# A change to a kernel

A Trainium2 kernel in raw Bass. Each change is traced through the code before it is run; then its result is given, and at the end why.

## The inputs

From the reference program:

~~~python
D_MODEL = 1024
BATCH = 1
SEQ = 512
DEPTH = 2
DEC_BATCH = 8
DEC_SEQ = 4
PAST_LEN = 512
PAGE_SIZE = 128
N_MIXERS = 2
N_ATTN_LAYERS = (DEPTH + 1) // 2
N_REC_LAYERS = DEPTH // 2
N_HEADS = 16
HEAD_DIM = D_MODEL // N_HEADS
KV_GROUPS = 2
HEADS_PER_GROUP = N_HEADS // KV_GROUPS
CMP_BLOCK = 32
CMP_STRIDE = 16
CMP_HIDDEN = 256
SEL_BLOCK = 64
SEL_TOPK = 16
WINDOW = 512
Q_BLOCK = 64
NSA_Q_COLS = N_HEADS * HEAD_DIM
NSA_KV_COLS = 6 * KV_GROUPS * HEAD_DIM
NSA_IN_COLS = NSA_Q_COLS + NSA_KV_COLS + 3 * N_HEADS
ATTN_SCALE = HEAD_DIM ** -0.5
FORCE_SCORE = 1e6
NEG_INF = -1e30
D_RNN = D_MODEL
RG_BLOCKS = 4
RG_BLOCK_DIM = D_RNN // RG_BLOCKS
RG_CONV = 4
RG_C = 8.0
D_FF = 3 * D_MODEL
FFN_CONV = 3
D_PLE = 256
ALPHA = (2 * DEPTH) ** 0.25
BETA = (8 * DEPTH) ** -0.25
LN_EPS = 1e-5
kernel_name = 'nsa_rglru_convffn_hybrid_step'
~~~

The reference program's inputs, by name, type and shape:

~~~text
x_prompt: float32 [1, 512, 1024]
x_sample: float32 [8, 4, 1024]
cache_nsa_kv: float32 [1, 40, 128, 4, 2, 64]
cache_nsa_win: float32 [1, 8, 512, 2, 2, 64]
state_rglru_h: float32 [1, 8, 1024]
state_rglru_conv: float32 [1, 8, 3, 1024]
state_ffn_conv: float32 [2, 8, 2, 6144]
page_table: int32 [8, 4]
p_prompt: float32 [2, 1, 512, 256]
p_sample: float32 [2, 8, 4, 256]
nsa_w_in: float32 [1, 1024, 1840]
nsa_w_out: float32 [1, 1024, 1024]
nsa_cmp_pe: float32 [1, 2, 32, 64]
nsa_cmp_w1: float32 [1, 2, 32, 64, 256]
nsa_cmp_b1: float32 [1, 2, 256]
nsa_cmp_w2: float32 [1, 2, 256, 64]
rg_w_in: float32 [1, 1024, 2048]
rg_conv_w: float32 [1, 4, 1024]
rg_conv_b: float32 [1, 1024]
rg_gate_a_w: float32 [1, 4, 256, 256]
rg_gate_a_b: float32 [1, 1024]
rg_gate_x_w: float32 [1, 4, 256, 256]
rg_gate_x_b: float32 [1, 1024]
rg_lambda: float32 [1, 1024]
rg_w_out: float32 [1, 1024, 1024]
ffn_w_up: float32 [2, 1024, 6144]
ffn_conv_w: float32 [2, 3, 6144]
ffn_conv_b: float32 [2, 6144]
ffn_w_down: float32 [2, 3072, 1024]
ln_mix_g: float32 [2, 1024]
ln_mix_b: float32 [2, 1024]
ln_ffn_g: float32 [2, 1024]
ln_ffn_b: float32 [2, 1024]
ple_w_proj: float32 [2, 256, 1024]
ple_w_gate: float32 [2, 1024, 1024]
~~~

## The kernel

This version passes the check below. Parts that the changes do not touch are left out, as marked.

~~~python
from contextlib import ExitStack
import numpy as np
import concourse.bass as bass
from concourse import mybir
F32 = mybir.dt.float32
F32R = mybir.dt.float32r
BF16 = mybir.dt.bfloat16
I32 = mybir.dt.int32
ALU = mybir.AluOpType
ACT = mybir.ActivationFunctionType
AX_X = mybir.AxisListType.X
P = 128
D = 1024
KT = D // P
SEQ = 512
NB, NS = 8, 4
HALF = 272
HP = 256
TOK = 2 * HALF
DW = HALF + 2
EARLY = 4
HD = 64
NJ = 8
PAGES = 4
NC = 31
SCALE = HD ** -0.5
NEG = -1e30
ALPHA = 4 ** 0.25
EPS = 1e-5
FT = 24
THIRD = 8
CH = KT * P
OPW = 4624
# ... lines 34 to 40 stand in the diff
OPENS = ("p1", "p2", "p5")
SUM_BANKS = (((2, 3), (0, 1), (4, 5)), ((6, 7), (0, 1), (2, 3)))
INTO = {"p1": (0, 0), "p2": (0, 0), "p5": (1, 1), "p6": (0, 1), "p3": (0, 1), "p7": (1, 1), "p4": (1, 0)}
PIECE_OF = {"p1": "first", "p2": "first", "p3": "main", "p6": "main", "p5": "sums", "p7": "lower", "p4": "lower"}
def plan():
    first_piece, first_item, first_chunk = {}, {}, {}
    taker, pair, bank, last_user = [], [], [], []
    piece, load_after, slot_of, turn_of, load_order = [], [], [], [], []
    turns, slot_freed = [0] * 4, [None] * 4
    where, piece_at = {}, {}
    state = {"plain": 1}
    def chunk(slot):
        slot_of.append(slot)
        turns[slot] += 1
        turn_of.append(turns[slot])
        load_after.append(slot_freed[slot])
        return len(slot_of) - 1
    def new_piece(kind, at):
        piece.append((kind, at))
        last_user.append(None)
        return len(piece) - 1
    def next_slot():
        state["plain"] ^= 1
        return state["plain"]
    def item(who, p, its_banks, pieces):
        o = len(taker)
        taker.append(who)
        pair.append(p)
        bank.append(its_banks)
        for c in pieces:
            last_user[c] = o
        return o
    def plain(name, tiles, takers, chunks_of, pair_of=None):
        n_chunks = 1 + max(max(chunks_of(n)) for n in range(tiles))
        first_piece[name], first_item[name] = len(piece), len(taker)
        base = len(piece)
        for _ in range(n_chunks):
            slot = next_slot()
            c = chunk(slot)
            first_chunk.setdefault(name, c)
            load_order.append(c)
            slot_freed[slot] = new_piece("plain", c)
        for n in range(tiles):
            p = pair_of(n) if pair_of else len(taker) % 2
            item(takers(n), p, (2 * p, 2 * p + 1), [base + c for c in chunks_of(n)])
    def crossed(name):
        first_piece[name], first_item[name] = len(piece), len(taker)
        for d in range(2):
            slots = (2, 3, next_slot(), next_slot())
            c = [chunk(slot) for slot in slots]
            if d == 0:
                load_order[-2:-2] = c[0:2]
                load_order.extend(c[2:4])
            else:
                load_order.extend((c[0], c[2], c[1], c[3]))
            at = {}
            for kind, pairs in (("first", (0, 1)), ("sums", (None,)), ("main", (0, 1)), ("lower", (0, 1))):
                for q in pairs:
                    at[kind, q] = new_piece(kind, None if q is None else c[2 * q + (kind == "lower")])
                    if kind == "main":
                        slot_freed[slots[2 * q]] = at[kind, q]
                    elif kind == "lower":
                        slot_freed[slots[2 * q + 1]] = at[kind, q]
            for step, q in STEPS:
                kind = PIECE_OF[step]
                x = at[kind, None if kind == "sums" else q]
                piece_at[name, d, step, q] = x
                where[name, d, step, q] = item("dve", None, (SUM_BANKS[d][SUM_OF[step]][q],), [x])
    one = lambda n: [n]
    plain("w_in", 15, lambda n: "act", one)
    plain("cmp", 8, lambda n: "dve" if n % 2 else "act", one)
    plain("w_out", 8, lambda n: "dve", one)
    for layer in (0, 1):
        if layer == 1:
            plain("rec", 8, lambda n: "act", one, lambda n: n % 2)
            plain("rgate0", 8, lambda n: "act", lambda n: [n // 4], lambda n: (n + 2) % 4)
            plain("gbr0", 2, lambda n: "act", one, lambda n: n + 2)
            plain("rgate1", 8, lambda n: "act", lambda n: [n // 4], lambda n: n % 4)
            plain("gbr1", 6, lambda n: "act", one, lambda n: (n + 1) % 2)
            plain("rg_out", 8, lambda n: "dve", one, lambda n: (n + 1) % 2)
        for t in range(3):
            plain(f"up{layer}{t}", 16, lambda n: "act", one, lambda n: (1, 0, 2, 3)[n % 4])
            if t in CROSSED:
# ... lines 124 to 130 left out
    before = [sorted({x for b in bank[o] for x in [max((x for x in range(o) if b in bank[x]), default=None)] if x is not None})
              for o in range(len(bank))]
# ... lines 133 to 153 left out
def build(nc, a, outs):
    ctx = ExitStack()
    with ctx:
# ... lines 157 to 333 left out
        FIRST_BLOCK, CMP_BLOCK_AT = [], {}
        n_blocks = 0
        for u in range(64):
            FIRST_BLOCK.append(n_blocks)
            n_blocks += 1 if narrow(u) else 2
            if u in CMP_TRANS_AT:
                CMP_BLOCK_AT[CMP_TRANS_AT[u]] = n_blocks
                n_blocks += 1
        FIRST_BLOCK += [n_blocks + v for v in range(5)]
        FIRST_PART = [0]
        for u in range(64):
            FIRST_PART.append(FIRST_PART[-1] + (1 if narrow(u) else 2))
        FIRST_PART += [FIRST_PART[64] + v for v in range(1, 5)]
        def parts_of(u):
            return (None,) if narrow(u) else (0, 1)
        def part(u, r):
            return FIRST_PART[u] + (2 if r == 1 else 1)
        def shares_free(u, r):
            return FIRST_BLOCK[u] + (1 if narrow(u) or r == 0 else 2)
        def blocks_done(u):
            return FIRST_BLOCK[u] + (1 if narrow(u) else 2)
        def scores_of(u, r=None):
            w = P * (unit(u)[0] + 1)
            if narrow(u):
                both = PS[:, 2 * (u % 2), 0:2 * w].rearrange("p (r k) -> p r k", r=2)
            else:
                both = PS[:, 2 * (u % 2):2 * (u % 2) + 2, 0:w]
            return both if r is None else both[:, r, :]
        def cmp_pairs(c):
            return PS[:, 6:8, :] if c < 2 else PS[:, 1:4:2, :]
        def sums_of(n):
            gg = group(n)[2]
            return PS[64 * gg:64 * gg + 64, 6 + n % 2, :].rearrange("p (j t) -> p j t", j=4)
        def heads_of(x, n):
            i, j, gg = group(n)
            c0 = (i // 2) * HALF + P * (i % 2)
            return x[64 * gg:64 * gg + 64, j:j + 4, c0:c0 + P]
        def side_by_side(dst, u, r):
            at = dst[:, :, 0:unit(u)[0] + 1, (u % 4) * P:(u % 4 + 1) * P]
            return at if r is None else at[:, r]
        def block_of(u, r, m):
            w = P * (unit(u)[0] + 1)
            if r is None:
                return PS[:, 4 + m % 2, 0:2 * w].rearrange("p (r k t) -> p r k t", r=2, t=P)
            return PS[:, 4 + m % 2, 0:w].rearrange("p (k t) -> p k t", t=P)
        def blocks_of(u):
            return [(FIRST_BLOCK[u], None)] if narrow(u) else [(FIRST_BLOCK[u] + r, r) for r in range(2)]
        def small_scores(v):
            return PS[:, 4 + v % 2, 96 * (v // 2):96 * (v // 2) + 96]
        def fresh(pms, r, n=4):
            return pms[:, 160 * r:160 * r + n]
        def probs_t(v):
            return PS[0:96, 6 + v % 2, 0:384].rearrange("p (r q) -> p r q", r=3)
        def cached_sums(v):
            return PS[:, 6 + v % 2, 0:192].rearrange("p (r d) -> p r d", r=3)
        def sample_out(hb):
            return PS[:, hb, 0:P]
        def maxima(v):
            at = 208 + 24 * v
            return SMALL[:, at:at + 3], SMALL[:, at + 4:at + 6], SMALL[:, at + 8:at + 13], SMALL[:, at + 16:at + 19]
        class Chain:
            def __init__(self, eng, s):
                self.eng, self.s, self.n = eng, s, 0
            def did(self, ins):
                self.n += 1
                ins.then_inc(self.s, 1)
            def sync(self):
                self.eng.wait_ge(self.s, self.n)
        def wait_taken(eng, o):
            who, n = taken(o)
            eng.wait_ge(act_took if who == "act" else dve_took, n)
        def up_item(layer, m):
            return O0[f"up{layer}{m // 16}"] + m % 16
        def down_item(layer, t, n):
            return O0[f"down{layer}{t}"] + n
        def product_item(layer, t, d, step, q):
            return WHERE[f"down{layer}{t}", d, step, q]
        def product_piece(layer, t, d, step, q):
            return PIECE_AT[f"down{layer}{t}", d, step, q]
        def product_bank(o):
# ... lines 414 to 420 stand in the diff
            return FIRST_BLOCK[n]
        def at_phase(eng, n):
            eng.wait_ge(phase_end, 3 * n)
            if n == 1:
                eng.wait_ge(tr_done, 2)
            elif n == 2:
                eng.wait_ge(ot_done, 2)
            elif n == 3:
                eng.wait_ge(tile_done, O0["rec"])
        def landed(eng, c):
            eng.wait_ge(raw_landed[SLOT_OF[c]], 16 * TURN_OF[c])
        def nth(c):
            return sum(1 for kind, _ in PIECE[:c + 1] if kind == PIECE[c][0])
        def split_source(c):
            kind, at = PIECE[c]
            return SUMS if kind == "sums" else RAW_HOME[SLOT_OF[at]]
        def split_hi(act, c):
            kind, at = PIECE[c]
            s = c % SLOTS
            if kind in ("plain", "first"):
                landed(act, at)
            elif kind == "main":
                act.wait_ge(s4_summed, nth(c))
            elif kind == "sums":
                act.wait_ge(s1_summed, 2 * nth(c))
            else:
                act.wait_ge(s3_summed, nth(c))
            if c >= SLOTS:
                act.wait_ge(tile_done, LAST_USER[c - SLOTS] + 1)
            nc.scalar.activation(HI[:, s * CH:(s + 1) * CH], split_source(c), ACT.Copy).then_inc(hi_ready, 1)
        def split_lo(dve, c):
            s = c % SLOTS
            dve.wait_ge(hi_ready, c + 1)
            nc.vector.tensor_tensor(LO[:, s * CH:(s + 1) * CH], split_source(c),
                                    HI[:, s * CH:(s + 1) * CH].bitcast(F32), ALU.subtract).then_inc(lo_ready, 1)
        class Splits:
            def __init__(self, eng, fn):
                self.eng, self.fn, self.c, self.cap = eng, fn, 0, N_PIECES
            def after(self, o, more=0):
                self.upto(min((USED_UP[o] if o >= 0 else 0) + AHEAD + more, self.cap))
            def upto(self, c):
                while self.c < c:
                    if self.c < N_PIECES:
                        self.fn(self.eng, self.c)
                    self.c += 1
        block = ctx.enter_context(nc.Block())
        @block.sync
        def _(sp):
            W = a["w_stream"]
            def load(c):
                sp.dma_start(RAW_HOME[SLOT_OF[c]], W[c * P:(c + 1) * P, :]).then_inc(raw_landed[SLOT_OF[c]], 16)
            load(0)
            for i in range(4):
                cols = slice(2 * i * TOK, 2 * (i + 1) * TOK)
                sp.dma_start(X[:, cols], a["x"][:, cols]).then_inc(x_landed[i], 16)
            load(1)
            for c in LOAD_ORDER[RAWS:]:
                if LOAD_AFTER[c] is not None:
                    sp.wait_ge(lo_ready, LOAD_AFTER[c] + 1)
                if SLOT_OF[c] == 2:
                    sp.wait_ge(ev_ready, EARLY * (1 if c < CHUNK0["rec"] else 2))
                if c == CHUNK0["w_out"]:
                    sp.wait_ge(page_landed, 16)
                    sp.wait_ge(s_done, FIRST_PART[56])
                    for m in range(16):
                        pg = sp.value_load(PAGE[0:1, 16 + m:17 + m], min_val=0, max_val=a["cache_sel"].shape[0] // P - 1)
                        sp.dma_start(kept(1, 0)[:, m // PAGES, m % PAGES, :], a["cache_sel"][bass.ds(pg * P, P), :])\
                            .then_inc(cache_landed[1], 16)
                    sp.wait_ge(s_done, FIRST_PART[64])
                    for bb in range(4):
                        sp.dma_start(CACHE1[1][:, bb * 1024:(bb + 1) * 1024], a["cache_win"][4 + bb]).then_inc(win_landed, 16)
                load(c)
            def store(c0, c1):
                sp.dma_start(outs["y"][:, c0:c1], X[:, c0:c1]).then_inc(y_out, 16)
            for k in range(KT - 1):
                sp.wait_ge(y_ready, KT + k + 1)
                store(k * TOK, (k + 1) * TOK)
            sp.wait_ge(y_half, 1)
            store((KT - 1) * TOK, (KT - 1) * TOK + HALF)
            sp.wait_ge(y_ready, 2 * KT)
# ... lines 501 to 503 left out
        def _(pool):
# ... lines 505 to 591 left out
            def tail(layer, ph):
# ... lines 593 to 613 left out
                for t in range(3):
                    for n in range(16):
                        first_tap(t, n)
                    if t == CROSSED[-1]:
# ... lines 618 to 634 left out
        def _(act):
# ... lines 636 to 886 left out
            def tail(layer):
# ... lines 888 to 890 left out
                _, _, bh3, _ = OPERANDS[1 - layer]
                up0 = up_item(layer, 0)
                nb = 48 * layer
                def tap_source(m):
                    n, o = m % 16, up_item(layer, m)
                    e = EXT[:, (n % 4) * U:(n % 4 + 1) * U]
                    es = e[:, 2 + SEQ:U].rearrange("p (h b c) -> p h b c", h=2, b=4)
                    act.wait_ge(tile_done, o + 1)
                    act.wait_ge(ext_free, nb + 4 * layer + m + 1)
                    if m < EARLY:
                        act.wait_ge(ev_ready, EARLY * layer + m + 1)
                        src, bias = halves(EV[m % 2]), SMALL[:, 401 + 2 * m:402 + 2 * m]
                    else:
                        src, bias = banks(o), ZERO
                    s.activation(e[:, 2:2 + SEQ].rearrange("p (h t) -> p h t", h=2), src[:, :, 0:HP], ACT.Identity, bias=bias)\
                        .then_inc(act_chain, 1)
                    s.activation(es[:, :, :, 2:6], src[:, :, HP:HALF].rearrange("p h (b s) -> p h b s", b=4),
                                 ACT.Identity, bias=bias).then_inc(act_took, 1)
                def gelu(p):
                    n = 2 * (p % 8)
                    act.wait_ge(ext_free, EXT0[layer] + 2 * p + 1)
                    act.wait_ge(prod_done, PROD0[layer] + p)
                    s.activation(G1[:, 0:UO], CV[:, (n % 4) * U:(n % 4) * U + UO], ACT.Gelu_apprx_tanh).then_inc(gelu_done, 1)
                def product_hi(p):
                    act.wait_ge(prod_done, PROD0[layer] + p + 1)
                    if p // 8 in CROSSED and p % 2 == 0:
                        act.wait_ge(t1_sum, 4 * crossed_before(layer, p // 8) + p % 8 // 2 + 1)
                        s.activation(bh3[:, p % 8, :], PR_EVEN[:, 0:TOK], ACT.Copy).then_inc(mid_hi, 1)
                    else:
                        s.activation(halves(bh3[:, p % 8, :]), product_halves(p), ACT.Copy).then_inc(mid_hi, 1)
                def operand_hi(t, j):
                    done = 4 * crossed_before(layer, t) + j
                    act.wait_ge(t_sum, 3 * done + 3)
                    s.activation(TH[:, j * TRIO:(j + 1) * TRIO], TF[:, j * TRIO:(j + 1) * TRIO], ACT.Copy).then_inc(t_hi, 1)
                delta(2 * layer)
                root(2 * layer)
                hi = lambda k: normal_hi(2 * layer, k, ah3, in_hi, par(f"ln_mb{layer}", k))
                splits.after(up0)
                tap_source(0)
                for k in range(4):
                    hi(k)
                splits.after(up0 + 1)
                tap_source(1)
                for k in range(4, 8):
                    hi(k)
                splits.after(up0 + 2)
                tap_source(2)
                tap_source(3)
                splits.after(up0 + 3)
                gelus = {4: (0,), 6: (1,), 7: (2,), 8: (3,), 9: (4,), 11: (5,), 13: (6,), 15: (7,)}
                highs = {5: 0, 6: 1, 8: 2, 9: 3, 10: 4, 12: 5, 14: 6}
                for t in range(3):
                    for n in range(16):
                        o = up_item(layer, 16 * t + n)
                        if t == 0 and n < EARLY:
                            continue
                        if t == 0 and n < 9:
                            act.wait_ge(tile_done, o + 1)
                            splits.after(o)
                        if n == 15:
                            gelu(8 * t + 7)
                        tap_source(16 * t + n)
                        splits.after(o, more=1 if t in CROSSED and n >= 12 else 0)
                        if t == 0:
                            if n == 6:
                                gelu(1)
                                product_hi(1)
                            else:
                                if n in highs:
                                    product_hi(highs[n])
                                for p in gelus.get(n, ()):
                                    if n < 15:
                                        gelu(p)
                            if n >= 12:
                                for k in (2 * n - 24, 2 * n - 23):
                                    act.wait_ge(in_lo, IN_COUNT[f"ln1_{layer}"] + k + 1)
                                    s.activation(X3[:, k, :], X3[:, k, :], ACT.Identity, bias=par(f"ln_mb{layer}", k)).then_inc(x_biased, 1)
                        elif n == 15:
                            pass
                        elif n % 2:
# ... lines 971 to 978 stand in the diff
                            for step, q in STEPS:
                                splits.upto(IN_A_ROW[product_item(layer, t, d, step, q)] + SLOTS)
                                if (d, step, q) == (0, "p1", 1):
                                    operand_hi(t, 3)
                    elif t < 2:
                        for n in range(8):
                            act.wait_ge(tile_done, down_item(layer, t, n) + 1)
                            splits.after(down_item(layer, t, n))
                chain.n += 48
                act.wait_ge(p_landed, 16 * (layer + 1))
                s.activation(ah[:, 0:2 * TOK], PRAW, ACT.Copy).then_inc(ph_ready, 1)
                idx = 2 * layer + 1
                centred(idx, down_item(layer, 2, 0))
                def proj(k):
                    o = O0[f"proj{layer}"] + k
                    act.wait_ge(tile_done, o + 1)
                    if k < 4:
                        act.wait_ge(pair_ready, 4 * idx + 3)
                    else:
                        act.wait_ge(var_done, 4 * idx + k // 2 + 1)
                    s.activation(halves(PP3[:, k, :]), banks(o), ACT.Copy).then_inc(act_took, 1)
                    splits.after(o, more=1 if k == 3 else 0)
                proj(0)
                delta(idx)
                proj(1)
                root(idx)
                for k in range(2, 6):
                    proj(k)
                hi = lambda k: normal_hi(idx, k, bh3, mid_hi, par(f"ln_fb{layer}", k))
                hi(0)
                proj(6)
                hi(1)
                proj(7)
                for k in range(2, KT):
                    hi(k)
                splits.after(O0[f"proj{layer}"] + 7, more=1)
                for k in range(KT):
                    o = O0[f"gate{layer}"] + k
                    if layer == 1 and k == 7:
                        act.wait_ge(y_ready, 14)
                        act.wait_ge(last_half, 1)
                        s.activation(LT[:, TOK:TOK + HALF], banks(o)[:, 0, :], ACT.Sigmoid).then_inc(last_gate, 1)
                        act.wait_ge(tile_done, o + 1)
                        s.activation(LT[:, TOK + HALF:2 * TOK], banks(o)[:, 1, :], ACT.Sigmoid).then_inc(act_took, 1)
                        continue
                    act.wait_ge(tile_done, o + 1)
                    if k >= 2:
                        act.wait_ge(y_ready, 8 * layer + k - 1)
                    s.activation(halves(LT[:, (k % 2) * TOK:(k % 2 + 1) * TOK]), banks(o), ACT.Sigmoid)\
                        .then_inc(act_took, 1)
                    splits.after(o)
                    if layer == 0:
                        act.wait_ge(y_ready, k + 1)
                        s.activation(XH3[:, k, :], X3[:, k, :], ACT.Copy).then_inc(in_hi, 1)
                        if k == 3:
                            act.wait_ge(lam_ready, 1)
                            s.activation(SMALL[:, 40:48], SMALL[:, 40:48], ACT.Exp, scale=-1.0).then_inc(sp_ready, 1)
            tail(0)
            s.activation(SMALL[:, 509:510], SMALL[:, 1:2], ACT.Copy).then_inc(phase_end, 1)
            at_phase(act, 3)
            for n in range(8):
                o = O0["rec"] + n
                act.wait_ge(tile_done, o + 1)
                if n >= 2:
                    act.wait_ge(rec_ready, n - 1)
                else:
                    act.wait_ge(lam_ready, 2)
                e = REXT[:, (n % 2) * UR:(n % 2 + 1) * UR]
                es = e[:, 3 + SEQ:UR].rearrange("p (h b c) -> p h b c", h=2, b=4)
                chain.did(s.activation(e[:, 3:3 + SEQ].rearrange("p (h t) -> p h t", h=2), banks(o)[:, :, 0:HP], ACT.Copy))
                s.activation(es[:, :, :, 3:7], banks(o)[:, :, HP:HALF].rearrange("p h (b s) -> p h b s", b=4),
                             ACT.Copy).then_inc(act_took, 1)
                splits.after(o)
                act.wait_ge(rec_ready, n + 1)
                s.activation(GH3[:, n, :], REC3[:, n, :], ACT.Copy).then_inc(mid_hi, 1)
            act.wait_ge(sp_ready, 2)
            def gate_values(n):
                o = gate_tile(n)
                act.wait_ge(tile_done, o + 1)
                s.activation(halves(RR3[:, n, :]), banks(o), ACT.Sigmoid, bias=par("ga_b", n)).then_inc(act_took, 1)
# ... lines 1059 to 1120 left out
        def _(dve):
# ... lines 1122 to 1577 left out
            def tail(layer):
# ... lines 1579 to 1639 left out
                def product(p):
# ... lines 1641 to 1646 left out
                    if p >= 2:
                        thirds = crossed_before(layer, (p - 2) // 8) + ((p - 2) // 8 in CROSSED)
                        pairs = 4 * thirds - (3 - (p - 2) % 8 // 2 if (p - 2) // 8 in CROSSED else 0)
# ... lines 1650 to 1654 left out
                def product_lo(p):
                    dve.wait_ge(mid_hi, MID_COUNT[f"ffn{layer}"] + p + 1)
                    dve.wait_ge(prod_done, PROD0[layer] + p + 1)
                    if p // 8 in CROSSED and p % 2 == 0:
                        sub_lo(bl3[:, p % 8, :], PR_EVEN[:, 0:TOK], bh3[:, p % 8, :], mid_lo)
                    else:
                        sub_lo(halves(bl3[:, p % 8, :]), product_halves(p), halves(bh3[:, p % 8, :]), mid_lo)
                def operand_lo(t, j):
                    dve.wait_ge(t_hi, 4 * crossed_before(layer, t) + j + 1)
                    at = slice(j * TRIO, (j + 1) * TRIO)
                    sub_lo(TL[:, at], TF[:, at], TH[:, at], t_lo)
                def second_less_first(t, j):
                    dve.wait_ge(prod_done, PROD0[layer] + 8 * t + 2 * j + 1)
                    v.tensor_tensor(PR_EVEN[:, HALF:2 * HALF], PR_EVEN[:, 2 * HALF:3 * HALF], PR_EVEN[:, 0:HALF], ALU.subtract)\
                        .then_inc(t1_sum, 1)
                def operand_sums(t, j):
                    at = lambda i: TF[:, j * TRIO + i * HALF:j * TRIO + (i + 1) * HALF]
                    dve.wait_ge(prod_done, PROD0[layer] + 8 * t + 2 * j + 2)
                    dve.wait_ge(t1_sum, 4 * crossed_before(layer, t) + j + 1)
                    v.tensor_tensor(at(0), PR_ODD[:, HALF:TOK], PR_EVEN[:, HALF:2 * HALF], ALU.subtract).then_inc(t_sum, 1)
                    v.tensor_tensor(at(1), PR_ODD[:, HALF:TOK], PR_EVEN[:, 2 * HALF:3 * HALF], ALU.subtract).then_inc(t_sum, 1)
                    dve.wait_ge(t_sum, 3 * (4 * crossed_before(layer, t) + j) + 1)
                    v.tensor_tensor(at(2), PR_ODD[:, 0:HALF], at(0), ALU.subtract).then_inc(t_sum, 1)
                def rows(t, d, q):
                    upper = RAW_HOME[SLOT_OF[PIECE[product_piece(layer, t, d, "p1", q)][1]]]
                    lower = RAW_HOME[SLOT_OF[PIECE[product_piece(layer, t, d, "p7", q)][1]]]
                    return [r.rearrange("p (k e c) -> p e k c", k=4, e=2) for r in (upper, lower)]
                def sums_of_rows(q):
                    return SUMS[:, q * BLOCK:(q + 1) * BLOCK].rearrange("p (k c) -> p k c", k=4)
                def pairs_before(t, d, q):
                    return 4 * crossed_before(layer, t) + 2 * d + q
                def s1_s3(t, d, q):
                    upper, lower = rows(t, d, q)
                    landed(dve, PIECE[product_piece(layer, t, d, "p7", q)][1])
                    if d or crossed_before(layer, t):
                        name = (layer, t, 0) if d else (layer, CROSSED[CROSSED.index(t) - 1], 1) if t != CROSSED[0] else \
                            (layer - 1, CROSSED[-1], 1)
                        dve.wait_ge(lo_ready, product_piece(*name, "p5", 0) + 1)
                    v.tensor_tensor(sums_of_rows(q), lower[:, 0], lower[:, 1], ALU.add).then_inc(s1_summed, 1)
                    landed(dve, PIECE[product_piece(layer, t, d, "p1", q)][1])
                    dve.wait_ge(s1_summed, pairs_before(t, d, q) + 1)
                    v.tensor_tensor(lower[:, 0], upper[:, 0], lower[:, 0], ALU.subtract).then_inc(s3_summed, 1)
                def s2_s4(t, d, q):
                    upper, _ = rows(t, d, q)
                    dve.wait_ge(lo_ready, product_piece(layer, t, d, "p1", q) + 1)
                    dve.wait_ge(s3_summed, pairs_before(t, d, q) + 1)
                    v.tensor_tensor(upper[:, 0], sums_of_rows(q), upper[:, 0], ALU.subtract).then_inc(s2_summed, 1)
                    dve.wait_ge(s2_summed, pairs_before(t, d, q) + 1)
                    v.tensor_tensor(upper[:, 1], upper[:, 1], upper[:, 0], ALU.subtract).then_inc(s4_summed, 1)
                touched = set()
                def one_product(t, d, step, q):
                    o = product_item(layer, t, d, step, q)
                    row, h = INTO[step]
                    k = 4 * d + 2 * q + row
                    if t == 0:
                        dve.wait_ge(x_biased, KT * layer + k + 1)
                    scale = 1.0 if t or (k, h) in touched else ALPHA
                    touched.add((k, h))
                    dve.wait_ge(tile_done, o + 1)
                    if (step, q) == ("p1", 0):
                        dve.wait_ge(dve_took, taken(o)[1] - 1)
                    elif step not in OPENS or step == "p2":
                        wait_taken(dve, product_item(layer, t, d, {"p2": "p1", "p6": "p1", "p3": "p6", "p7": "p5", "p4": "p7"}[step], q))
                    v.scalar_tensor_tensor(out=x_half(k, h), in0=x_half(k, h), scalar=scale, in1=product_bank(o), op0=ALU.mult,
                                           op1=ALU.add).then_inc(dve_took, 1)
                for t in range(3):
                    for n in range(16):
                        if t == 0 and n in lead:
                            splits.after(up0 + lead[n])
                        taps(16 * t + n)
                        if n == 15 and t in CROSSED:
                            product(8 * t + 7)
                        if t or n >= 9:
                            splits.after(up_item(layer, 16 * t + n), more=1 if t in CROSSED and n >= 12 else 0)
                        if n % 2 and not (n == 15 and t in CROSSED):
                            product(8 * t + n // 2)
                        elif n and n % 2 == 0:
                            product_lo(8 * t + n // 2 - 1)
                        if t not in CROSSED:
                            continue
                        if n % 4 == 1:
# ... lines 1736 to 1743 stand in the diff
                            s2_s4(t, 0, 0)
                    product_lo(8 * t + 7)
                    if t in CROSSED:
                        s2_s4(t, 0, 1)
                        for d in range(2):
                            for step, q in STEPS:
                                if (d, step, q) == (0, "p1", 1):
                                    operand_lo(t, 3)
                                one_product(t, d, step, q)
                                if (d, step, q) == (0, "p3", 1):
                                    s1_s3(t, 1, 1)
                                splits.upto(IN_A_ROW[product_item(layer, t, d, step, q)] + SLOTS)
                                if (d, step, q) == (0, "p7", 1):
                                    s1_s3(t, 1, 0)
                                elif d == 0 and step == "p4":
                                    s2_s4(t, 1, q)
                    elif t < 2:
                        for n in range(8):
                            dve.wait_ge(x_biased, KT * layer + n + 1)
                            residual(down_item(layer, t, n), n, 1.0 if t else ALPHA)
                            splits.after(down_item(layer, t, n))
                dve.wait_ge(ph_ready, layer + 1)
                sub_lo(al[:, 0:2 * TOK], PRAW, ah[:, 0:2 * TOK], pl_ready)
                idx = 2 * layer + 1
                centred(idx, down_item(layer, 2, 0), 1.0)
                for k in range(2):
                    splits.after(O0[f"proj{layer}"] + k)
                centre_again(idx, range(0, 2))
                variance(idx)
                centre_again(idx, range(2, 4))
                inverse_root(idx)
                lo = lambda k: lo_part(k, bh3, bl3, mid_hi, MID_COUNT[f"ln2_{layer}"], mid_lo, idx, par(f"ln_fb{layer}", k))
                scaled = lambda k: normal(idx, k, par(f"ln_fg{layer}", k))
                scaled(0)
                scaled(1)
                splits.after(O0[f"proj{layer}"] + 3)
                lo(0)
                splits.after(O0[f"proj{layer}"] + 3, more=1)
                scaled(2)
                lo(1)
                scaled(3)
                lo(2)
                centre_again(idx, range(4, 6))
                lo(3)
                chain.sync()
                scaled(4)
                scaled(5)
                centre_again(idx, range(6, 8))
                lo(4)
                chain.sync()
                scaled(6)
                scaled(7)
                lo(5)
                for k in (6, 7):
                    splits.after(O0[f"proj{layer}"] + k)
                lo(6)
                lo(7)
                splits.after(O0[f"proj{layer}"] + 7, more=1)
                for k in range(KT):
                    o = O0[f"gate{layer}"] + k
                    lt = LT[:, (k % 2) * TOK:(k % 2 + 1) * TOK]
                    if layer == 1 and k == 7:
                        for h, (gate, at, done) in enumerate(((last_gate, 1, y_half), (act_took, taken(o)[1], y_ready))):
                            dve.wait_ge(gate, at)
                            chain.did(v.tensor_tensor(half(PP3[:, k, :], h), half(PP3[:, k, :], h), half(lt, h), ALU.mult))
                            chain.sync()
                            v.scalar_tensor_tensor(out=half(X3[:, k, :], h), in0=half(X3[:, k, :], h),
                                                   scalar=par(f"ln_fb{layer}", k), in1=half(PP3[:, k, :], h),
                                                   op0=ALU.add, op1=ALU.add).then_inc(done, 1)
                        continue
                    dve.wait_ge(act_took, taken(o)[1])
                    chain.did(v.tensor_tensor(PP3[:, k, :], PP3[:, k, :], lt, ALU.mult))
                    chain.sync()
                    v.scalar_tensor_tensor(out=X3[:, k, :], in0=X3[:, k, :], scalar=par(f"ln_fb{layer}", k), in1=PP3[:, k, :],
                                           op0=ALU.add, op1=ALU.add).then_inc(y_ready, 1)
                    splits.after(o)
                    if layer == 0:
                        dve.wait_ge(in_hi, IN_COUNT["x1"] + k + 1)
                        sub_lo(XL3[:, k, :], X3[:, k, :], XH3[:, k, :], in_lo)
                        if k == 2:
# ... lines 1824 to 1961 left out
        def _(pe):
# ... lines 1963 to 2274 left out
            def tail(layer):
# ... lines 2276 to 2305 left out
                for t in range(3):
# ... lines 2307 to 2319 left out
                    if t in CROSSED:
# ... lines 2321 to 2496 left out
~~~

## The check

Each version is built for the chip and then run in the instruction-level simulator with its race detector on. The run must end, and the outputs must be finite and agree with the reference within bounds. A version can fail by a data race, a semaphore race, a deadlock, NaN or inf, wrong values, a read of memory that it has not written, or a refusal by the build. The simulator fills memory that was never written with NaN and refuses most reads of bytes that still belong to an earlier tile.

## Change 1, to the kernel above

~~~diff
--- before.py
+++ after.py
@@ -34,7 +34,7 @@
 OPR = OPW // 8
 CUT = 288
 IN_TILES = ["kcmp", "vcmp", "ksel", "vsel", "kwin", "vwin", "gate"] + ["q"] * 8
-CROSSED = (1,)
+CROSSED = (0, 1)
 STEPS = (("p1", 0), ("p1", 1), ("p2", 0), ("p2", 1), ("p5", 0), ("p5", 1), ("p6", 0), ("p6", 1),
          ("p3", 0), ("p7", 0), ("p7", 1), ("p3", 1), ("p4", 0), ("p4", 1))
 SUM_OF = {"p1": 0, "p6": 0, "p7": 0, "p4": 0, "p2": 1, "p5": 2, "p3": 2}
@@ -414,7 +414,7 @@
             return PS[:, BANK[o][0], 0:HALF]
         def x_half(k, h):
             return X3[:, k, h * HALF:(h + 1) * HALF]
-        sums_split_at = (5, 9, 13)
+        sums_split_at = ((8, 11, 13), (5, 9, 13), (5, 9, 13))
         def crossed_before(layer, t):
             return len(CROSSED) * layer + sum(1 for x in CROSSED if x < t)
         def transposed(n):
@@ -971,8 +971,8 @@
                             gelu(8 * t + n // 2)
                         elif n:
                             product_hi(8 * t + n // 2 - 1)
-                        if t in CROSSED and n in sums_split_at:
-                            operand_hi(t, sums_split_at.index(n))
+                        if t in CROSSED and n in sums_split_at[t]:
+                            operand_hi(t, sums_split_at[t].index(n))
                     product_hi(8 * t + 7)
                     if t in CROSSED:
                         for d in range(2):
@@ -1736,8 +1736,8 @@
                             second_less_first(t, n // 4)
                         elif n % 4 == 3:
                             operand_sums(t, n // 4)
-                        if n in sums_split_at:
-                            operand_lo(t, sums_split_at.index(n))
+                        if n in sums_split_at[t]:
+                            operand_lo(t, sums_split_at[t].index(n))
                         if n in (12, 13):
                             s1_s3(t, 0, n - 12)
                         elif n == 14:
~~~

### Trace

1. Diff, hunk by hunk.
 - `CROSSED = (0, 1)`: third 0 of both layers moves from eight plain down tiles to 28 crossed items. This touches the `plan()` tables, RAW slots 2 and 3, SUMS, TF/TH/TL, PR_EVEN, and `t1_sum`, `t_sum`, `t_hi`, `t_lo`, `s1_summed` to `s4_summed`.
 - `sums_split_at` becomes one tuple per third, (8, 11, 13) for t = 0.
 - ACT's `operand_hi` call indexes it by t.
 - DVE's `operand_lo` call indexes it by t.

2. Counters. `crossed_before` gives 0, 1, 2, 3 for (layer, t) = (0,0), (0,1), (1,0), (1,1). The `t_sum` threshold for j is `3 * done + 3`: 3, 6, 9, 12 at first, then from 15. DVE's `operand_sums` increments three times per pair in the same order, and `second_less_first` increments `t1_sum` once. The counts agree.

3. Does ACT stall at t = 0, where gelus run late? DVE n=1 runs `product(0)`, which needs `gelu(0)`, issued at ACT n=4. `tap_source(4)` needs only the EXT slot of tap 0, already finished. DVE n=3 needs `gelu(1)` at ACT n=6, and tap 6 reuses slot 2, freed at DVE n=2 before `product_lo(0)`. That `product_lo(0)` needs `product_hi(0)` at ACT n=5, which needs `t1_sum` ≥ 1 from DVE n=1. No cycle. An `operand_hi` at n=5 would have waited for `gelu(1)` behind itself on ACT; the new tuple avoids this.

4. j=0 at n=8: ACT issues tap 8, `product_hi(2)` (`t1_sum` ≥ 2, DVE n=5), `gelu(3)`, then `operand_hi` (`t_sum` ≥ 3, DVE n=3). DVE n=7 `product(3)` needs `gelu(3)`, which precedes the new wait. DVE n=8 does `product_lo(3)`, released at ACT n=9, then `operand_lo`. ACT's new wait needs only DVE n=3, so ACT reaches n=9.

5. j=1 at n=11: `t_sum` ≥ 6 comes from DVE n=7; `gelu(5)` is issued before it, so DVE n=11 proceeds. j=2 at n=13: `t_sum` ≥ 9 comes from DVE n=11. j=3: ACT waits 12 after `p1, 1`'s splits; DVE gives it at n=15, where `gelu(7)` precedes `tap_source(15)`. All four close.

6. Can `s1_s3(0, 0, 1)` at n=13 wait for a chunk that cannot land? Its lower chunk reuses the slot of up tile 15, and SP waits for that piece's `lo_ready`. DVE's `splits.after(..., more=1)` precedes it at n=13 and ACT's precedes `gelu(6)`. t = 0 takes the same branches as t = 1 for n ≥ 9. Both engines pass the same count, so the sequences match. The AHEAD value is left out; the already crossed third needs the same prefetch.

7. Slot 2 now loads during the first up third. It waits for `ev_ready` 4, or 8 in layer 1. Could it overwrite EV while ACT reads it? RAW_HOME is left out. SP's preceding loads already waited for `lo_ready` of late up pieces, whose ACT split follows `tap_source(3)`, so early EV readers precede it.

8. Residual values. `touched` is empty per tail. At t=0, `p1` takes (0,0) with ALPHA and `p2` the same half with 1.0; `p6` opens (0,1), `p5` (1,1), `p4` (1,0), each with ALPHA once. `p3` and `p7` then use 1.0. All 16 halves over d, q are scaled exactly once. `x_biased` for k = 0..7 comes at ACT n=12..15, before ACT's product loop; each `one_product` waits k+1.

9. Reuse between the two thirds. t=1 TF writes follow DVE's own `operand_lo`, which waited `t_hi`, so ACT's read is finished. t=1 TH writes follow `tap_source`'s `tile_done` of later up items; the Trainium skill states that matmuls complete in program order, so PE reads of TH are over. TL writes follow DVE's own `tile_done` waits. SUMS at (0,1) waits `lo_ready` of (layer, 0, d=1)'s `p5` piece, and layer 1 t=0 names (0, 1, 1). Ordered.

10. PR_EVEN: `product(8)` has p−2 = 6, giving thirds = 1 and pairs = 4, matching four pairs at t=0. The lines using it, the PE loop and the stream layout are left out; the PE loop branches on `t in CROSSED`, as far as shown. Pool's `CROSSED[-1]` stays 1.

11. Forecast: no printed line fails. The riskiest new access is ACT's TF read at n=8, closed by `t_sum` ≥ 3 from DVE n=3 with `gelu(1)` already issued. Remaining doubt is unseen aliasing of TF, SUMS and slots 2 and 3 during t = 0. A pass is expected.

Verdict before the run: it passes the check (chance of passing: 73 in 100).

### Result

The version passed the check. It also gave the right result on a Trainium2 chip.

## Why change 1 passed

A near version deadlocked:

~~~text
DeadlockException: Deadlock detected!
simulate(): machine quiescent with 9 timeline(s) still parked — deadlock:
  Core 0: ACT waits for DVE, DVE waits for ACT.
  Core 0: ACT is stuck at I-3710 (Activation, kernel.py:924): t_sum (Sem109) is 0 and must be >= 3. DVE I-6761 (TensorTensor, kernel.py:1674) would add 1, but comes 7 instructions after I-6749, where DVE is stuck; 47 more instructions would add to it.
  Core 0: DVE is stuck at I-6749 (TensorTensor, kernel.py:454): hi_ready (Sem112) is 40 and must be >= 41. ACT I-3714 (Activation, kernel.py:450) would add 1, but comes 2 instructions after I-3710, where ACT is stuck; 206 more instructions would add to it.
[cut]
~~~

From that version to this one:

~~~diff
--- before.py
+++ after.py
@@ -415,5 +415,5 @@
         def x_half(k, h):
             return X3[:, k, h * HALF:(h + 1) * HALF]
-        sums_split_at = (5, 9, 13)
+        sums_split_at = ((8, 11, 13), (5, 9, 13), (5, 9, 13))
         def crossed_before(layer, t):
             return len(CROSSED) * layer + sum(1 for x in CROSSED if x < t)
@@ -972,6 +972,6 @@
                         elif n:
                             product_hi(8 * t + n // 2 - 1)
-                        if t in CROSSED and n in sums_split_at:
-                            operand_hi(t, sums_split_at.index(n))
+                        if t in CROSSED and n in sums_split_at[t]:
+                            operand_hi(t, sums_split_at[t].index(n))
                     product_hi(8 * t + 7)
                     if t in CROSSED:
@@ -1737,6 +1737,6 @@
                         elif n % 4 == 3:
                             operand_sums(t, n // 4)
-                        if n in sums_split_at:
-                            operand_lo(t, sums_split_at.index(n))
+                        if n in sums_split_at[t]:
+                            operand_lo(t, sums_split_at[t].index(n))
                         if n in (12, 13):
                             s1_s3(t, 0, n - 12)
~~~

The riskiest point is where ACT's in-order queue first waits on `t_sum`, in `operand_hi(0, 0)`. The first-third tables run `gelu(1)` only at n = 6, so pair 0's sums come late.

The near version put that call at n = 5. Its message shows ACT parked at `t_sum` ≥ 3 with value 0. DVE is parked in `split_lo`, with `hi_ready` 40 and needing 41. `plan()` gives 15 + 8 + 8 = 31 earlier pieces, so c = 40 is up tile 9's piece. ACT's `split_hi` for it comes 2 instructions behind its own wait, likely in the `splits.after(o)` of n = 6. DVE's first `t_sum` add lies 7 instructions behind its wait. That is a cycle. If `product(1)`, whose lines are left out, waits for `gelu(1)`, that would have closed a second one; the run shown did not stop there.

With `(8, 11, 13)`, ACT has issued the splits of n = 6 to 8 and `gelu(1)` to `gelu(3)` before that wait. At n = 8 `product_hi(2)` already waits for `t1_sum` ≥ 2, which DVE adds at n = 5, after issuing pair 0's sums at n = 3. The later wait therefore adds no new ordering demand. The rule, that an engine must not wait on something requiring a later instruction of its own queue, comes from the code and the message.

The trace in hindsight. The forecast was right. Steps 3 and 4 decided it: step 3 saw that `operand_hi` at n = 5 would block `gelu(1)`, a real edge, but omitted DVE's split of piece 40, the edge on which the near version stopped.

Step 6, "t = 0 takes the same branches as t = 1 for n ≥ 9", is false for ACT: it enters `if t == 0:`, with `product_hi(3)` at n = 9 and the `x_biased` work from n = 12. The `splits.after` counts do match.

Step 3's EXT claims rest on left-out lines, as do step 6's AHEAD and step 7's RAW_HOME argument. The pass settles those aliasing and prefetch doubts for the simulator run; the chip result was also right.

To carry over. When a stage with different prologue tables gains a cross-engine wait at a fixed loop index, list what the producer needs before its increment, prefetch splits included. Check that the waiting engine issues all of it before the new wait.
